# A change to a kernel

A Trainium2 kernel in Tile. Each change is traced through the code before it is run; then its result is given, and at the end why.

## The inputs

From the reference program:

~~~python
D_MODEL = 1024
BATCH = 1
SEQ = 2048
DEPTH = 1
CHUNK = 64
N_MIXERS = 2
N_POOL_LAYERS = (DEPTH + N_MIXERS - 1) // N_MIXERS
N_GLA_LAYERS = DEPTH // N_MIXERS
POOL_WIDTH = D_MODEL
POOL_WINDOWS = (2, 4, 8, 16)
POOL_GROUPS = len(POOL_WINDOWS)
POOL_GROUP_DIM = POOL_WIDTH // POOL_GROUPS
GLA_HEADS = 4
GLA_KEY_WIDTH = D_MODEL // 2
GLA_VALUE_WIDTH = D_MODEL
GLA_HEAD_K = GLA_KEY_WIDTH // GLA_HEADS
GLA_HEAD_V = GLA_VALUE_WIDTH // GLA_HEADS
GLA_GATE_RANK = 16
GLA_GATE_NORMALIZER = 16.0
GLA_IN_WIDTH = 2 * GLA_KEY_WIDTH + 2 * GLA_VALUE_WIDTH + GLA_GATE_RANK
RMS_EPS = 1e-6
GRID_W = 64
NA_W = D_MODEL // 2
NA_HEAD_DIM = 64
NA_HEADS = NA_W // NA_HEAD_DIM
NA_KH = 8
NA_KW = 16
ML_W = D_MODEL // 2
ML_HEADS = 4
ML_HEAD_DIM = ML_W // ML_HEADS
MIX_W = NA_W + ML_W
ML_CHUNK = 64
CONV_W = 5
EPS = 1e-6
IN_SPLITS = (NA_W,) * 4 + (ML_W,) * 5 + (ML_HEADS,) * 4
IN_W = 4 * NA_W + 5 * ML_W + 4 * ML_HEADS
_drawn_inputs = setup_inputs
def setup_inputs(seed=0):
    out = dict(first_inputs(seed))
    for name, value in second_inputs(seed + 1).items():
        if name != "x":
            out[name + "_2"] = value
    return out
def setup_inputs(seed=0):
    import zlib
    import numpy as np
    out = dict(_drawn_inputs(seed))
    spreads = {}
    factors = {'norm_w': 3.917,
     'pool_group_b': 5.295,
     'final_norm_w': 2.858,
     'b_ada_2': 4.042,
     'norm_w_2': 2.854,
     'conv_b_2': 64.0,
     'rpb_2': 8.0,
     'ml_norm_w_2': 3.64}
    for name, (base, spread) in spreads.items():
        noise = np.random.default_rng([zlib.crc32(name.encode()), seed]).standard_normal(out[name].shape)
        drawn = base * np.exp(spread * noise) if base else spread * noise
        out[name] = __import__('jax').numpy.asarray(drawn.astype(out[name].dtype))
    for name, factor in factors.items():
        out[name] = (out[name] * factor).astype(out[name].dtype)
    return out
~~~

## The kernel

This version passes the check below. Parts that the changes do not touch are left out, as marked.

~~~python
from contextlib import ExitStack, contextmanager
import numpy as np
import concourse.bass as bass
from concourse import mybir
F32 = mybir.dt.float32
F32R = mybir.dt.float32r
I32 = mybir.dt.int32
AF = mybir.ActivationFunctionType
ALU = mybir.AluOpType
PSUM = bass.MemoryType.PSUM
DRAM = bass.MemoryType.DRAM
T = 2048
D = 1024
HT = 1024
NEG = -1.0e30
EPS = 1e-6
EMC = 4.0 * float(np.sqrt(128.0))
V_NW, V_GB, V_PS, V_FW, V_NW2, V_FN2 = 0, 8, 16, 24, 32, 40
V_BADA = 48
V_BIN = 72
V_CW = 96
V_CB = 136
V_MLN = 144
NV = 148
C_ID, C_MF, C_MB, C_CORR = 0, 128, 256, 384
C_CM = 384 + 64
NCST = C_CM + 80
CM_COLS = ([i * 128 for i in range(8)] + [1536 + i * 128 for i in range(4)]
           + [2048 + i * 128 for i in range(8)] + [4096 + i * 128 for i in range(4)])
CMQ, CMK, CMZ, CMM, CMY = 0, 4, 8, 12, 20
KR0 = (0, 4, 12, 20)
NKR = (12, 16, 16, 12)
KC0 = (0, 8, 24, 40)
KCW = (24, 32, 32, 24)
CC = (0, 1, 1, 2)
CCW = (24, 32, 24)
def body(nc, tc, a, out):
    ctx = ExitStack()
    def pool(name, **k):
        return ctx.enter_context(tc.tile_pool(name=name, **k))
    cp = pool("const", bufs=1)
    wp = pool("wts", bufs=2)
    dp = pool("dram", bufs=1, space=DRAM)
    pacc = pool("pacc", bufs=2, space=PSUM)
    pps = pool("pps", bufs=1, space=PSUM)
    def acc():
        return pacc.tile([128, 512], F32, name="acc", tag="acc")
    @contextmanager
    def prio(base):
        old = tc.cur_priority
        tc.cur_priority = base
        yield
        tc.cur_priority = old
    def ps(tag="ps"):
        return pps.tile([128, 512], F32, name="ps", tag=tag, bufs={"ps": 3, "nst": 2, "no": 1}[tag])
    vec = cp.tile([128, NV], F32, name="vec")
    nc.sync.dma_start(vec, a["vec"])
    cst = cp.tile([128, NCST], F32, name="cst")
    nc.sync.dma_start(cst, a["cst"])
    ident = cst[:, C_ID:C_ID + 128]
    ones = cp.tile([128, 128], F32, name="ones")
    nc.vector.memset(ones, 1.0)
    def col(c, n=1):
        return vec[:, c:c + n]
    d_wp = [dp.tile([128, 8, 128], F32, name=f"d_wp{j}") for j in range(8)]
    d_h = [[dp.tile([128, HT], F32, name=f"d_h{n}_{x}") for x in range(2)] for n in range(8)]
    d_qk = [dp.tile([128, T], F32, name=f"d_qk{i}") for i in range(8)]
    d_z = [[dp.tile([128, HT], F32, name=f"d_z{i}_{x}") for x in range(2)] for i in range(8)]
    d_ml = dp.tile([8, 128, T], F32, name="d_ml")
    d_nv = dp.tile([T, 512], F32, name="d_nv")
    d_vw = [dp.tile([32, KCW[x], 512], F32, name=f"d_vw{x}") for x in range(4)]
    d_mv = dp.tile([T, 512], F32, name="d_mv")
    d_mo = dp.tile([T, 512], F32, name="d_mo")
    d_r = [dp.tile([128, T], F32, name=f"d_r{i}") for i in range(4)]
    d_rm = dp.tile([4, 128, T], F32, name="d_rm")
    d_h1 = [dp.tile([128, 512], F32, name=f"d_h1_{c}") for c in range(16)]
    d_hs = dp.tile([T, 512], F32, name="d_hs")
    d_ui = dp.tile([128, 2, 128], F32, name="d_ui")
    d_f = [dp.tile([128, HT], F32, name=f"d_f{n}") for n in range(8)]
    d_dc = dp.tile([128, 1], F32, name="d_dc")
    d_ti = [dp.tile([8, 16, 23, CCW[x]], F32, name=f"d_ti{x}") for x in range(3)]
    d_tf = [dp.tile([8, 16, 15, CCW[x]], F32, name=f"d_tf{x}") for x in range(3)]
    mod = cp.tile([128, 24], F32, name="mod")
    cs = cp.tile([128, 8], F32, name="cs")
    def split(hi, lo, src):
        nc.scalar.copy(hi, src)
        nc.vector.tensor_tensor(out=lo, in0=src, in1=hi.bitcast(F32), op=ALU.subtract)
    def load_w(src, width=128, kparts=8):
        n = kparts * width
        raw = wp.tile([128, n], F32, name="wraw", tag="wraw", bufs=1)
        nc.sync.dma_start(raw, src)
        w = wp.tile([128, 2, kparts, width], F32R, name="whl", tag="whl")
        split(w[:, 0].rearrange("p k n -> p (k n)"), w[:, 1].rearrange("p k n -> p (k n)"), raw)
        return w
    def proj_ko(w, xs):
        ps_ = [acc(), acc()]
        for k in range(8):
            for b in range(2):
                s = slice(b * 512, b * 512 + 512)
                nc.tensor.matmul(ps_[b], w[:, 0, k], xs[k][:, 0, s], start=(k == 0), stop=False)
                nc.tensor.matmul(ps_[b], w[:, 0, k], xs[k][:, 1, s], start=False, stop=False)
                nc.tensor.matmul(ps_[b], w[:, 1, k], xs[k][:, 0, s], start=False, stop=(k == 7))
        return [(ps_[b], slice(b * 512, b * 512 + 512)) for b in range(2)]
    def proj_cm(w, xs):
        for b in range(2):
            p = acc()
            s = slice(b * 512, b * 512 + 512)
            for k in range(8):
                nc.tensor.matmul(p, w[:, 0, k], xs[k][:, 0, s], start=(k == 0), stop=False)
                nc.tensor.matmul(p, w[:, 0, k], xs[k][:, 1, s], start=False, stop=False)
                nc.tensor.matmul(p, w[:, 1, k], xs[k][:, 0, s], start=False, stop=(k == 7))
            yield p, s
    def rsqrt(pool_, v, shape, tag, last=None):
        y = pool_.tile(shape, F32, name=tag + "y", tag=tag + "y")
        t = pool_.tile(shape, F32, name=tag + "t", tag=tag + "t")
        yi = y.bitcast(I32)
        nc.vector.tensor_scalar(out=yi, in0=v.bitcast(I32), scalar1=1, scalar2=None, op0=ALU.logical_shift_right)
        nc.vector.tensor_scalar(out=yi, in0=yi, scalar1=-1.0, scalar2=float(0x5F3759DF), op0=ALU.mult, op1=ALU.add)
        for it in range(3):
            nc.vector.scalar_tensor_tensor(out=t, in0=y, scalar=-0.5, in1=y, op0=ALU.mult, op1=ALU.mult)
            nc.vector.tensor_tensor(out=t, in0=t, in1=v, op=ALU.mult)
            nc.vector.scalar_tensor_tensor(out=last if (last is not None and it == 2) else y, in0=t, scalar=1.5,
                                           in1=y, op0=ALU.add, op1=ALU.mult)
        return y if last is None else last
    def token_sums(sq, n=8):
        p = acc()
        for b in range(n):
            nc.tensor.matmul(p[:, b:b + 1], sq[:, b * 128:b * 128 + 128], ones[:, 0:1], start=True, stop=True)
        return p[:, 0:n]
    def bcast(pool_, r, dst, n=8):
        for b0 in range(0, n, 4):
            p = acc()
            for b in range(b0, b0 + 4):
                dg = pool_.tile([128, 128], F32, name="dg", tag="dg")
                nc.vector.tensor_scalar(out=dg, in0=ident, scalar1=r[:, b:b + 1], scalar2=None, op0=ALU.mult)
                nc.tensor.matmul(p[:, (b - b0) * 128:(b - b0) * 128 + 128], ones, dg, start=True, stop=True)
            nc.scalar.copy(dst[:, b0 * 128:b0 * 128 + 512], p)
    def fold(g):
        u = [bigt(), bigt()]
        gw = bigt(512).rearrange("p (c n) -> p c n", c=2)
        for c in range(2):
            nc.sync.dma_start(u[c], a["uT"][g * 2 + c])
            nc.sync.dma_start(gw[:, c], a["gw"][g * 2 + c])
        st = [bigt().rearrange("p (k n) -> p k n", n=256) for _ in range(2)]
        for k2 in range(4):
            p = ps()
            for kk in range(2):
                k = k2 * 2 + kk
                for c in range(2):
                    nc.tensor.matmul(p[:, kk * 256:kk * 256 + 256], u[c][:, k * 128:k * 128 + 128], gw[:, c],
                                     start=(c == 0), stop=(c == 1))
            nc.vector.tensor_copy(st[k2 // 2][:, (k2 % 2) * 2:(k2 % 2) * 2 + 2].rearrange("p k n -> p (k n)"), p)
        for c in range(2):
            for x in range(2):
                nc.sync.dma_start(d_wp[g * 2 + c][:, 4 * x:4 * x + 4], st[x][:, :, c * 128:c * 128 + 128])
    def ada_start(ct):
        nc.sync.dma_start(ct, bass.AP(tensor=a["c"].tensor, offset=0, ap=[[0, 128], [1, D]]))
        nc.scalar.activation(out=ct, in_=ct, func=AF.Silu)
    def ada_rows(j, ct, w):
        nc.sync.dma_start(w, a["wada"][j])
        nc.vector.tensor_tensor_reduce(out=w, in0=w, in1=ct, scale=1.0, scalar=0.0, op0=ALU.mult,
                                       op1=ALU.add, accum_out=mod[:, j:j + 1])
    def ada_end():
        nc.vector.tensor_tensor(out=mod, in0=mod, in1=col(V_BADA, 24), op=ALU.add)
        nc.vector.scalar_tensor_tensor(out=cs, in0=mod[:, 8:16], scalar=1.0, in1=col(V_NW2, 8), op0=ALU.add, op1=ALU.mult)
        nc.vector.tensor_tensor(out=cs, in0=cs, in1=col(V_FW, 8), op=ALU.mult)
    def tables(x, tb):
        if True:
            W = CCW[x]
            m0 = (0, 24, 56)[x]
            tv = tb[:, 0:23 * W].rearrange("p (a b) -> p a b", b=W)
            sh = (0, -8, -8)[x]
            for h in range(8):
                nc.sync.dma_start(tv[h * 16:h * 16 + 16, 4:19],
                                  bass.AP(tensor=a["rpb"].tensor, offset=16 + sh + 465 * h, ap=[[1, 16], [31, 15], [1, W]]))
            mk = cst[:, C_CM + m0:C_CM + m0 + W]
            nc.gpsimd.tensor_tensor(out=tv[:, 4:19], in0=tv[:, 4:19],
                                    in1=mk[:, None, :].to_broadcast([128, 15, W]), op=ALU.add)
            nc.sync.dma_start(d_tf[x].rearrange("h q r c -> (h q) (r c)"), tv[:, 4:19].rearrange("p a b -> p (a b)"))
            for r0, r1 in ((0, 7), (15, 23)):
                nc.gpsimd.memset(tv[:, r0:r1], NEG)
            nc.sync.dma_start(d_ti[x].rearrange("h q r c -> (h q) (r c)"), tv.rearrange("p a b -> p (a b)"))
    ap = pool("act", bufs=8)
    big = pool("big", bufs=5)
    def act_tile(dt=F32R):
        return ap.tile([128, 2, HT], dt, name="act", tag="act")
    def bigt(n=HT):
        return big.tile([128, HT + 16], F32, name="big", tag="big")[:, 0:n]
    tc.cur_priority = 1000000
    r1c = [cp.tile([128, 8], F32, name=f"r1c{x}") for x in range(2)]
    rrc = [cp.tile([128, 8], F32, name=f"rrc{x}") for x in range(2)]
    def h2_half(hf, rrb):
        bcast(cp, rrc[hf], rrb)
        hs = []
        for k in range(8):
            h = bigt()
            nc.sync.dma_start(h, d_h[k][hf])
            nc.vector.scalar_tensor_tensor(out=h, in0=h, scalar=cs[:, k:k + 1], in1=rrb, op0=ALU.mult, op1=ALU.mult)
            x = act_tile()
            sh = mod[:, k:k + 1]
            if k % 2 == 0:
                nc.scalar.activation(out=x[:, 0], in_=h, func=AF.Identity, bias=sh)
                nc.vector.scalar_tensor_tensor(out=x[:, 1], in0=h, scalar=sh, in1=x[:, 0].bitcast(F32),
                                               op0=ALU.add, op1=ALU.subtract)
            else:
                nc.scalar.activation(out=h, in_=h, func=AF.Identity, bias=sh)
                nc.scalar.copy(x[:, 0], h)
                nc.gpsimd.tensor_tensor(out=x[:, 1], in0=h, in1=x[:, 0].bitcast(F32), op=ALU.subtract)
            hs.append(x)
        return hs
    with tc.tile_pool(name="b1y", bufs=8) as yp, tc.tile_pool(name="b1", bufs=1) as bp:
        halo = bp.tile([128, 8, 16], F32, name="halo")
        nc.vector.memset(halo, 0.0)
        for hf in range(2):
            t0 = hf * HT
            xs = []
            ssq = bp.tile([128, HT], F32, name="ssq", tag="ssq")
            for k in range(8):
                xr = bigt()
                nc.sync.dma_start(xr, a["xT"][k][:, t0:t0 + HT])
                x = act_tile()
                nc.vector.tensor_scalar(out=x[:, 0], in0=xr, scalar1=col(V_NW + k), scalar2=None, op0=ALU.mult)
                nc.vector.scalar_tensor_tensor(out=x[:, 1], in0=xr, scalar=col(V_NW + k), in1=x[:, 0].bitcast(F32),
                                               op0=ALU.mult, op1=ALU.subtract)
                if k == 0:
                    nc.scalar.activation(out=ssq, in_=xr, func=AF.Square)
                else:
                    nc.scalar.activation(out=xr, in_=xr, func=AF.Square)
                    nc.gpsimd.tensor_tensor(out=ssq, in0=ssq, in1=xr, op=ALU.add)
                xs.append(x)
            p = token_sums(ssq)
            v = bp.tile([128, 8], F32, name="v8", tag="v8")
            nc.vector.tensor_scalar(out=v, in0=p, scalar1=1.0 / D, scalar2=EPS, op0=ALU.mult, op1=ALU.add)
            r = rsqrt(bp, v, [128, 8], "rs8")
            rbc = bp.tile([128, HT], F32, name="rbc", tag="rbc")
            bcast(bp, r, rbc)
            ys = []
            if hf == 0:
                fold(0)
            for j in range(8):
                g = j // 2
                if hf == 0 and j % 2 == 1 and g < 3:
                    fold(g + 1)
                if hf == 1:
                    if j == 0:
                        ct = bp.tile([128, HT], F32, name="ct", tag="ssq")
                        ada_start(ct)
                    for jj in range(3 * j, 3 * j + 3):
                        ada_rows(jj, ct, bigt())
                elif 1 <= j <= 3:
                    tables(j - 1, bigt())
                w = load_w(a["wgate"][j])
                sg = bp.tile([128, HT], F32, name="sg", tag="sg")
                for p, s in proj_cm(w, xs):
                    nc.vector.tensor_tensor(out=sg[:, s], in0=p, in1=rbc[:, s], op=ALU.mult)
                nc.scalar.activation(out=sg, in_=sg, func=AF.Silu)
                w = load_w(d_wp[j].rearrange("p a b -> p (a b)"))
                zt = bp.tile([128, 16 + HT], F32, name="zt", tag="zt", bufs=2)
                nc.gpsimd.tensor_copy(zt[:, 0:16], halo[:, j])
                for p, s in proj_cm(w, xs):
                    nc.vector.tensor_tensor(out=zt[:, 16 + s.start:16 + s.stop], in0=p, in1=rbc[:, s], op=ALU.mult)
                if hf == 0:
                    nc.gpsimd.tensor_copy(halo[:, j], zt[:, HT:HT + 16])
                win = 2 << g
                prev = zt
                for i in range(g + 1):
                    c0 = 16 - (win - (2 << i))
                    s = bp.tile([128, 16 + HT], F32, name="wsum", tag="wsum", bufs=2)
                    sh = 1 << i
                    nc.vector.tensor_tensor(out=s[:, c0:], in0=prev[:, c0:], in1=prev[:, c0 - sh:16 + HT - sh], op=ALU.add)
                    prev = s
                if hf == 0:
                    nc.vector.tensor_tensor(out=prev[:, 16:16 + win - 1], in0=prev[:, 16:16 + win - 1],
                                            in1=cst[:, C_CORR + 16 * g:C_CORR + 16 * g + win - 1], op=ALU.mult)
                pz = bigt()
                nc.vector.scalar_tensor_tensor(out=pz, in0=prev[:, 16:], scalar=1.0 / win, in1=zt[:, 16:],
                                               op0=ALU.mult, op1=ALU.subtract)
                nc.vector.scalar_tensor_tensor(out=pz, in0=pz, scalar=col(V_GB + j), in1=sg, op0=ALU.add, op1=ALU.mult)
                y = yp.tile([128, 2, HT], F32R, name="y", tag="y")
                nc.scalar.activation(out=y[:, 0], in_=pz, func=AF.Identity, scale=col(V_PS + j))
                nc.vector.scalar_tensor_tensor(out=y[:, 1], in0=pz, scalar=col(V_PS + j), in1=y[:, 0].bitcast(F32),
                                               op0=ALU.mult, op1=ALU.subtract)
                ys.append(y)
            if hf == 1:
                ada_end()
            ss1 = bp.tile([128, HT], F32, name="ss1", tag="ss1")
            ss2 = bp.tile([128, HT], F32, name="ss2", tag="rbc")
            for n in range(8):
                xr = bp.tile([128, 16 + HT], F32, name="xr", tag="zt", bufs=2)[:, 0:HT]
                nc.sync.dma_start(xr, a["xT"][n][:, t0:t0 + HT])
                w = load_w(a["wpo"][n])
                h = bp.tile([128, 16 + HT], F32, name="h", tag="wsum", bufs=2)[:, 0:HT]
                for p, s in proj_cm(w, ys):
                    nc.vector.tensor_tensor(out=h[:, s], in0=p, in1=xr[:, s], op=ALU.add)
                nc.sync.dma_start(d_h[n][hf], h)
                for s_, sc, sq in ((ss1, 1.0, xr), (ss2, col(V_FW + n), h)):
                    if n == 0:
                        nc.scalar.activation(out=s_, in_=h, func=AF.Square, scale=sc)
                    else:
                        nc.scalar.activation(out=sq, in_=h, func=AF.Square, scale=sc)
                        nc.gpsimd.tensor_tensor(out=s_, in0=s_, in1=sq, op=ALU.add)
            p = token_sums(ss1)
            v = bp.tile([128, 8], F32, name="v8", tag="v8")
            nc.vector.tensor_scalar(out=v, in0=p, scalar1=1.0 / D, scalar2=EPS, op0=ALU.mult, op1=ALU.add)
            r1 = r1c[hf]
            rsqrt(bp, v, [128, 8], "rs8", last=r1)
            p = token_sums(ss2)
            v = bp.tile([128, 8], F32, name="v8", tag="v8")
            nc.vector.tensor_tensor(out=v, in0=r1, in1=r1, op=ALU.mult)
            nc.vector.tensor_tensor(out=v, in0=p, in1=v, op=ALU.mult)
            nc.vector.tensor_scalar(out=v, in0=v, scalar1=1.0 / D, scalar2=EPS, op0=ALU.mult, op1=ALU.add)
            r2 = rsqrt(bp, v, [128, 8], "rs8")
            nc.vector.tensor_tensor(out=rrc[hf], in0=r1, in1=r2, op=ALU.mult)
        with prio(2000000):
            hs0 = h2_half(0, bp.tile([128, HT], F32, name="rrb", tag="sg"))
    mix = ExitStack()
    one = mix.enter_context(tc.tile_pool(name="one", bufs=1))
    nap1 = mix.enter_context(tc.tile_pool(name="na", bufs=2))
    mlp = mix.enter_context(tc.tile_pool(name="ml", bufs=2))
    carry = one.tile([128, 8, 4], F32, name="carry")
    nc.vector.memset(carry, 0.0)
    gt = one.tile([128, 2, 128], F32, name="gt")
    def cm_chunk(hf, hs, i, proj=proj_cm):
        b = col(V_BIN + i)
        pr = proj(load_w(a["wcm"][i]), hs)
        t0 = hf * HT
        if i < CMZ:
            st = bigt()
            for p, s in pr:
                if i < CMK:
                    nc.vector.tensor_scalar(out=st[:, s], in0=p, scalar1=b, scalar2=0.125, op0=ALU.add, op1=ALU.mult)
                else:
                    nc.scalar.activation(out=st[:, s], in_=p, func=AF.Identity, bias=b)
            nc.sync.dma_start(d_qk[i][:, t0:t0 + HT], st)
        elif i < CMM or i >= CMY:
            j = i - CMZ if i < CMM else 4 + i - CMY
            st = bigt()
            th = bigt()
            for p, s in pr:
                nc.scalar.activation(out=st[:, s], in_=p, func=AF.Identity, bias=b)
            nc.scalar.activation(out=th, in_=st, func=AF.Tanh, scale=0.5)
            nc.vector.scalar_tensor_tensor(out=st, in0=th, scalar=1.0, in1=st, op0=ALU.add, op1=ALU.mult)
            nc.sync.dma_start(d_z[j][hf], st)
        else:
            j = i - CMM
            n = HT + 4
            u = bigt(n if hf == 0 else n + 2)
            if hf == 0:
                nc.gpsimd.memset(u[:, 0:2], 0.0)
                o, no = 2, HT - 2
            else:
                nc.gpsimd.tensor_copy(u[:, 0:4], carry[:, j])
                nc.gpsimd.memset(u[:, HT + 4:HT + 6], 0.0)
                o, no = 4, HT + 2
            for p, s in pr:
                nc.scalar.activation(out=u[:, o + s.start:o + s.stop], in_=p, func=AF.Identity, bias=b)
            if hf == 0:
                nc.gpsimd.tensor_copy(carry[:, j], u[:, HT - 2:HT + 2])
            y = bigt(no)
            nc.vector.tensor_scalar(out=y, in0=u[:, 0:no], scalar1=col(V_CW + j), scalar2=col(V_CB + j),
                                    op0=ALU.mult, op1=ALU.add)
            for t in range(1, 5):
                nc.vector.scalar_tensor_tensor(out=y, in0=u[:, t:t + no], scalar=col(V_CW + 8 * t + j), in1=y,
                                               op0=ALU.mult, op1=ALU.add)
            nc.scalar.activation(out=u[:, 0:no], in_=y, func=AF.Tanh, scale=0.5)
            nc.vector.scalar_tensor_tensor(out=y, in0=u[:, 0:no], scalar=1.0, in1=y, op0=ALU.add, op1=ALU.mult)
            t0 = 0 if hf == 0 else HT - 2
            nc.sync.dma_start(d_ml[j][:, t0:t0 + no], y)
    TMOFF = (0, 256, 512, 768, 1040, 1296)
    def tm_chunk(hf, hs, i):
        wd = 272 if i == 3 else 256
        ws = [load_w(a[f"wtm{i}"][kh], wd, 4) for kh in range(2)]
        bb = one.tile([128, 272], F32, name="btm", tag="btm", bufs=1)
# ... lines 374 to 402 left out
    def na_pair(rb, hp, nap, nb, stag):
# ... lines 404 to 408 left out
        for hh in range(2):
            kraw = nap.tile([128, 1024], F32, name="kraw", tag="naraw", bufs=nb["naraw"])
            src = d_qk[CMK + hp][hh * 64:hh * 64 + 64, kr0 * 64:kr0 * 64 + nk]
            nc.sync.dma_start(kraw[:, 0:nk], bass.AP(tensor=src.tensor, offset=src.offset, ap=[[0, 2], [T, 64], [1, nk]]))
            qraw = nap.tile([128, 1024], F32, name="qraw", tag="naraw", bufs=nb["naraw"])
            src = d_qk[hp][hh * 64:hh * 64 + 64, rb * 512:rb * 512 + 512]
            nc.sync.dma_start(qraw[:, 0:512], bass.AP(tensor=src.tensor, offset=src.offset, ap=[[0, 2], [T, 64], [1, 512]]))
            kt = nap.tile([128, 1024], F32R, name="kt", tag="kt", bufs=nb["kt"])
# ... lines 417 to 419 left out
            qt = nap.tile([128, 2, 4, 8, 16], F32R, name="qt", tag="qt", bufs=nb["qt"])
# ... lines 421 to 426 left out
        ot = nap.tile([128, 8, 64], F32, name="ot", tag="ot", bufs=1)
        for cb in range(4):
            W = KCW[cb]
# ... lines 430 to 432 left out
            vraw = nap.tile([128, 4, 128], F32, name="vraw", tag="vraw", bufs=1)
# ... lines 434 to 436 left out
            vt = nap.tile([128, 2, 4, 128], F32R, name="vt", tag="vt", bufs=nb["vt"])
# ... lines 438 to 440 left out
            for hh in range(2):
                h = 2 * hp + hh
                bt = nap.tile([128, 512], F32, name="bt", tag="bt", bufs=nb["bt"])
# ... lines 444 to 462 left out
                sm = nap.tile([128, 4], F32, name="sm", tag="sm", bufs=4)
# ... lines 464 to 470 left out
                tp = ps("nst")
                tt = nap.tile([128, 2, 4, 128], F32R, name="tt", tag="tt", bufs=nb["tt"])
# ... lines 473 to 488 left out
    cols = [one.tile([128, 128], F32, name=f"gcol{i}") for i in range(3)]
    dec = one.tile([128, 128], F32, name="dec")
    Cst = [one.tile([128, 4, 129], F32, name=f"C{dr}") for dr in range(2)]
    v1 = [one.tile([128, 4, 129], F32, name=f"v1_{dr}") for dr in range(2)]
# ... lines 493 to 495 left out
    def ml_gates():
        if True:
            room = [mlp.tile([128, HT], F32, name="mlg", tag=t, bufs=2) for t in ("mqk", "ui", "ui")]
            used = [0]
            def t_(n, w=128, p_=128):
                k, o = divmod(used[0], HT)
                if o + w > HT:
                    k, o = k + 1, 0
                used[0] = k * HT + o + w
                return room[k][0:p_, o:o + w]
# ... lines 506 to 546 left out
            def rev(ap_):
                return bass.AP(tensor=ap_.tensor, offset=ap_.offset + 127, ap=[list(ap_.ap[0]), [-1, 128]])
            def nat(dst, fn):
                fn(dst[0:64], lambda t: t[0:64])
                fn(rev(dst[64:128]), lambda t: t[64:128])
# ... lines 552 to 567 left out
    def ml_step(dr, c, i):
        t0 = c * 128
        def rid(h):
            return dr * 64 + h * 16 + i
        qk = mlp.tile([128, 8, 128], F32, name="mqk", tag="mqk", bufs=2)
# ... lines 573 to 576 left out
        ui = mlp.tile([128, 4, 2, 128], F32, name="ui", tag="ui", bufs=2)
# ... lines 578 to 591 left out
        pp = mlp.tile([128, 4, 128], F32, name="pp", tag="pp", bufs=2)
        nc.vector.tensor_tensor(out=pp, in0=s.rearrange("p (h t) -> p h t", h=4), in1=ub, op=ALU.mult)
        ks = mlp.tile([128, 4, 128], F32, name="ks", tag="ks", bufs=2)
        nc.scalar.copy(ks.rearrange("p a b -> p (a b)"), kt)
        wv = mlp.tile([128, 4, 129], F32, name="wv", tag="wv", bufs=2)
# ... lines 597 to 616 left out
        d2 = mlp.tile([128, 4], F32, name="d2", tag="d2", bufs=2)
# ... lines 618 to 624 left out
        hs = mlp.tile([128, 512], F32, name="hs", tag="hs", bufs=2)
        first = i < 8
        if not first:
            h1 = mlp.tile([128, 512], F32, name="h1", tag="h1", bufs=1)
# ... lines 629 to 638 left out
    def ml_finish(c2):
        t0 = c2 * 256
# ... lines 641 to 645 left out
        mv = one.tile([128, 8, 2], F32, name="mv", tag="mv", bufs=2)
        hv = hs.rearrange("p c (h e) -> p (c h) e", e=128)
        for x in range(8):
            stt = one.tile([128, 6], F32, name="bst", tag="bst", bufs=4)
            nc.vector.bn_stats(out=stt, in_=hv[:, x])
            nc.vector.bn_aggr(out=mv[:, x], in_=stt)
        vr = one.tile([128, 8], F32, name="vr", tag="vr", bufs=2)
# ... lines 653 to 665 left out
        ys = []
# ... lines 667 to 680 left out
    def out_half(hf, ys, fins):
        r1b = one.tile([128, HT], F32, name="r1b", tag="r1b")
        bcast(cp, r1c[hf], r1b)
        ss = one.tile([128, HT], F32, name="fss", tag="fss")
        fin = []
        for n in range(8):
            hr = one.tile([128, HT], F32, name="hr", tag="hr", bufs=3)
            nc.sync.dma_start(hr, d_h[n][hf])
            nc.vector.scalar_tensor_tensor(out=hr, in0=hr, scalar=col(V_FW + n), in1=r1b, op0=ALU.mult, op1=ALU.mult)
            f = fins[n] if fins else hr
            for p, s in proj_cm(load_w(a["wout"][n]), ys):
                nc.vector.scalar_tensor_tensor(out=f[:, s], in0=p, scalar=mod[:, 16 + n:17 + n], in1=hr[:, s],
                                               op0=ALU.mult, op1=ALU.add)
            if fins is None:
                nc.sync.dma_start(d_f[n], f)
            if n == 0:
                nc.scalar.activation(out=ss, in_=f, func=AF.Square)
            else:
                nc.scalar.activation(out=hr, in_=f, func=AF.Square)
                nc.gpsimd.tensor_tensor(out=ss, in0=ss, in1=hr, op=ALU.add)
            fin.append(f)
        p = token_sums(ss)
        v = one.tile([128, 8], F32, name="fv8", tag="fv8")
        nc.vector.tensor_scalar(out=v, in0=p, scalar1=1.0 / D, scalar2=EPS, op0=ALU.mult, op1=ALU.add)
        r = rsqrt(one, v, [128, 8], "frs")
        rb_ = one.tile([128, HT], F32, name="rb_", tag="rb_")
        bcast(cp, r, rb_)
        for n in range(8):
            f = fin[n]
            if fins is None:
                f = one.tile([128, HT], F32, name="hr", tag="hr", bufs=3)
                nc.sync.dma_start(f, d_f[n])
            nc.vector.scalar_tensor_tensor(out=f, in0=f, scalar=col(V_FN2 + n), in1=rb_, op0=ALU.mult, op1=ALU.mult)
            nc.sync.dma_start(out[n][:, hf * HT:hf * HT + HT], f)
    def p2_main(hf, hs):
        cm_chunk(hf, hs, CMM, proj_ko)
        tm_chunk(hf, hs, 3)
        tm_chunk(hf, hs, 2)
        for i in range(CMM + 1, CMY):
            cm_chunk(hf, hs, i)
        for hp in range(4):
            cm_chunk(hf, hs, CMK + hp)
            cm_chunk(hf, hs, CMQ + hp)
        tm_chunk(hf, hs, 0)
        tm_chunk(hf, hs, 1)
        for x in range(4):
            nc.gpsimd.dma_start(d_vw[x][hf * 16:hf * 16 + 16],
                                d_nv[hf * HT:hf * HT + HT].rearrange("(r c) e -> r c e", c=64)[:, KC0[x]:KC0[x] + KCW[x]])
    def p2_fill(hf, hs):
        tm_chunk(hf, hs, 4)
        tm_chunk(hf, hs, 5)
        for i in list(range(CMZ, CMM)) + list(range(CMY, CMY + 4)):
            cm_chunk(hf, hs, i, proj_ko if i == CMY + 3 else proj_cm)
    with prio(2000000):
        p2_main(0, hs0)
    with prio(6000000):
        p2_fill(0, hs0)
    with prio(3000000):
        hs1 = h2_half(1, bigt())
        p2_main(1, hs1)
    with prio(6500000):
        p2_fill(1, hs1)
    nb1 = dict(naraw=2, kt=2, qt=2, vt=2, bt=3, tt=2)
    with prio(2500000):
        for hp in range(4):
            na_pair(0, hp, nap1, nb1, "nst")
    with prio(3400000):
        ml_gates()
    with prio(3500000):
        for i in range(16):
            ml_step(0, i, i)
            ml_step(1, 15 - i, i)
            if i % 4 == 1:
                na_pair(1, i // 4, nap1, nb1, "nst")
    mix.close()
    one = pool("fone", bufs=1)
    with tc.tile_pool(name="na2", bufs=2) as nap2:
        nb2 = dict(naraw=3, kt=3, qt=3, vt=3, bt=4, tt=3)
        with prio(7000000):
            for rb in (2, 3):
                for hp in range(4):
                    na_pair(rb, hp, nap2, nb2, "ps")
    with prio(6800000):
        for c2 in (0, 1, 2, 3, 7, 6, 5, 4):
            ml_finish(c2)
    y2p = pool("y2", bufs=8)
    tc.cur_priority = 7500000
    ys = y_half(0, lambda k: act_tile())
    ys1 = y_half(1, lambda k: y2p.tile([128, 2, HT], F32R, name="y2", tag="y2"))
    with prio(7600000):
        out_half(0, ys, None)
    tc.cur_priority = 8000000
    ft = [act_tile(F32) for _ in range(4)]
    out_half(1, ys1, [ft[n // 2][:, n % 2] for n in range(8)])
    ctx.close()
def lay(inp):
    f = lambda k: np.asarray(inp[k])
    c_ = np.ascontiguousarray
    o = {}
    o["xT"] = c_(f("x")[0].T.reshape(8, 128, T))
    W = f("pool_in_w")[0]
    ch = lambda w: c_(w.reshape(8, 128, w.shape[1] // 128, 128).transpose(2, 1, 0, 3).reshape(-1, 128, 1024))
    o["uT"] = c_(W[:, :D].T.reshape(8, 128, D))
    o["gw"] = c_(f("pool_group_w")[0].reshape(8, 128, 256))
    o["wgate"] = ch(W[:, D:])
    o["wpo"] = ch(f("pool_out_w")[0])
    wi = f("w_in_2")[0]
    o["wcm"] = ch(np.concatenate([wi[:, c:c + 128] for c in CM_COLS], axis=1))
# ... lines 789 to 826 left out
def kernel(**inputs):
    import concourse.bacc as _bacc
    import concourse.tile as _tile
    from concourse.bass_utils import run_bass_kernel_spmd as _run
    nc = _bacc.Bacc("TRN2", target_bir_lowering=False, num_devices=1)
    arrays = lay(inputs)
    a = {k: nc.dram_tensor(k, v.shape, F32, kind="ExternalInput").ap() for k, v in arrays.items()}
    out = nc.dram_tensor("outT", (8, 128, T), F32, kind="ExternalOutput").ap()
    with _tile.TileContext(nc, schedule_with_timeline_sim=True) as tc:
        body(nc, tc, a, out)
    r = _run(nc, [arrays], core_ids=[0])
    return np.ascontiguousarray(np.asarray(r.results[0]["outT"]).reshape(D, T).T)[None]
~~~

## The check

Each version is built for the chip and then run in the instruction-level simulator with its race detector on. The run must end, and the outputs must be finite and agree with the reference within bounds. A version can fail by a data race, a semaphore race, a deadlock, NaN or inf, wrong values, a read of memory that it has not written, or a refusal by the build. The simulator fills memory that was never written with NaN and refuses most reads of bytes that still belong to an earlier tile. Tile gives a tile its slot at its first write; tiles of one tag take their slots in the order in which the code first writes them, while other ready work may be reordered; a deadlock over slots is found when the kernel is built.

## Change 1, to the kernel above

~~~diff
--- before.py
+++ after.py
@@ -101,9 +101,9 @@
                 nc.tensor.matmul(ps_[b], w[:, 0, k], xs[k][:, 1, s], start=False, stop=False)
                 nc.tensor.matmul(ps_[b], w[:, 1, k], xs[k][:, 0, s], start=False, stop=(k == 7))
         return [(ps_[b], slice(b * 512, b * 512 + 512)) for b in range(2)]
-    def proj_cm(w, xs):
+    def proj_cm(w, xs, tag=None):
         for b in range(2):
-            p = acc()
+            p = ps(tag) if tag else acc()
             s = slice(b * 512, b * 512 + 512)
             for k in range(8):
                 nc.tensor.matmul(p, w[:, 0, k], xs[k][:, 0, s], start=(k == 0), stop=False)
@@ -122,10 +122,12 @@
             nc.vector.scalar_tensor_tensor(out=last if (last is not None and it == 2) else y, in0=t, scalar=1.5,
                                            in1=y, op0=ALU.add, op1=ALU.mult)
         return y if last is None else last
-    def token_sums(sq, n=8):
+    def token_sums(*sq, n=8):
         p = acc()
         for b in range(n):
-            nc.tensor.matmul(p[:, b:b + 1], sq[:, b * 128:b * 128 + 128], ones[:, 0:1], start=True, stop=True)
+            for x, q in enumerate(sq):
+                nc.tensor.matmul(p[:, b:b + 1], q[:, b * 128:b * 128 + 128], ones[:, 0:1], start=(x == 0),
+                                 stop=(x == len(sq) - 1))
         return p[:, 0:n]
     def bcast(pool_, r, dst, n=8):
         for b0 in range(0, n, 4):
@@ -190,7 +192,6 @@
     r1c = [cp.tile([128, 8], F32, name=f"r1c{x}") for x in range(2)]
     rrc = [cp.tile([128, 8], F32, name=f"rrc{x}") for x in range(2)]
     def h2_half(hf, rrb):
-        bcast(cp, rrc[hf], rrb)
         hs = []
         for k in range(8):
             h = bigt()
@@ -211,94 +212,41 @@
     with tc.tile_pool(name="b1y", bufs=8) as yp, tc.tile_pool(name="b1", bufs=1) as bp:
         halo = bp.tile([128, 8, 16], F32, name="halo")
         nc.vector.memset(halo, 0.0)
-        for hf in range(2):
-            t0 = hf * HT
+        def x_tiles(hf):
             xs = []
-            ssq = bp.tile([128, HT], F32, name="ssq", tag="ssq")
+            sums = [bp.tile([128, HT], F32, name="ssq", tag="ssq"), bp.tile([128, HT], F32, name="ssq2", tag="sg")][:2 - hf]
             for k in range(8):
-                xr = bigt()
-                nc.sync.dma_start(xr, a["xT"][k][:, t0:t0 + HT])
                 x = act_tile()
-                nc.vector.tensor_scalar(out=x[:, 0], in0=xr, scalar1=col(V_NW + k), scalar2=None, op0=ALU.mult)
+                if hf == 0:
+                    raw = yp.tile([128, 2, HT], F32, name="xraw", tag="y")
+                    xr, sq = raw[:, 0], raw[:, 1]
+                else:
+                    xr = sq = bigt()
+                nc.sync.dma_start(xr, a["xT"][k][:, hf * HT:hf * HT + HT])
+                if hf == 0 and k % 2 == 1:
+                    nc.scalar.activation(out=x[:, 0], in_=xr, func=AF.Copy, scale=col(V_NW + k))
+                else:
+                    nc.vector.tensor_scalar(out=x[:, 0], in0=xr, scalar1=col(V_NW + k), scalar2=None, op0=ALU.mult)
                 nc.vector.scalar_tensor_tensor(out=x[:, 1], in0=xr, scalar=col(V_NW + k), in1=x[:, 0].bitcast(F32),
                                                op0=ALU.mult, op1=ALU.subtract)
-                if k == 0:
+                ssq = sums[k % len(sums)]
+                if k < len(sums):
                     nc.scalar.activation(out=ssq, in_=xr, func=AF.Square)
                 else:
-                    nc.scalar.activation(out=xr, in_=xr, func=AF.Square)
-                    nc.gpsimd.tensor_tensor(out=ssq, in0=ssq, in1=xr, op=ALU.add)
+                    nc.scalar.activation(out=sq, in_=xr, func=AF.Square)
+                    eng = nc.vector if k % len(sums) == 1 else nc.gpsimd
+                    eng.tensor_tensor(out=ssq, in0=ssq, in1=sq, op=ALU.add)
                 xs.append(x)
-            p = token_sums(ssq)
+            return xs, sums
+        def x_norm(sums):
+            p = token_sums(*sums)
             v = bp.tile([128, 8], F32, name="v8", tag="v8")
             nc.vector.tensor_scalar(out=v, in0=p, scalar1=1.0 / D, scalar2=EPS, op0=ALU.mult, op1=ALU.add)
             r = rsqrt(bp, v, [128, 8], "rs8")
             rbc = bp.tile([128, HT], F32, name="rbc", tag="rbc")
             bcast(bp, r, rbc)
-            ys = []
-            if hf == 0:
-                fold(0)
-            for j in range(8):
-                g = j // 2
-                if hf == 0 and j % 2 == 1 and g < 3:
-                    fold(g + 1)
-                if hf == 1:
-                    if j == 0:
-                        ct = bp.tile([128, HT], F32, name="ct", tag="ssq")
-                        ada_start(ct)
-                    for jj in range(3 * j, 3 * j + 3):
-                        ada_rows(jj, ct, bigt())
-                elif 1 <= j <= 3:
-                    tables(j - 1, bigt())
-                w = load_w(a["wgate"][j])
-                sg = bp.tile([128, HT], F32, name="sg", tag="sg")
-                for p, s in proj_cm(w, xs):
-                    nc.vector.tensor_tensor(out=sg[:, s], in0=p, in1=rbc[:, s], op=ALU.mult)
-                nc.scalar.activation(out=sg, in_=sg, func=AF.Silu)
-                w = load_w(d_wp[j].rearrange("p a b -> p (a b)"))
-                zt = bp.tile([128, 16 + HT], F32, name="zt", tag="zt", bufs=2)
-                nc.gpsimd.tensor_copy(zt[:, 0:16], halo[:, j])
-                for p, s in proj_cm(w, xs):
-                    nc.vector.tensor_tensor(out=zt[:, 16 + s.start:16 + s.stop], in0=p, in1=rbc[:, s], op=ALU.mult)
-                if hf == 0:
-                    nc.gpsimd.tensor_copy(halo[:, j], zt[:, HT:HT + 16])
-                win = 2 << g
-                prev = zt
-                for i in range(g + 1):
-                    c0 = 16 - (win - (2 << i))
-                    s = bp.tile([128, 16 + HT], F32, name="wsum", tag="wsum", bufs=2)
-                    sh = 1 << i
-                    nc.vector.tensor_tensor(out=s[:, c0:], in0=prev[:, c0:], in1=prev[:, c0 - sh:16 + HT - sh], op=ALU.add)
-                    prev = s
-                if hf == 0:
-                    nc.vector.tensor_tensor(out=prev[:, 16:16 + win - 1], in0=prev[:, 16:16 + win - 1],
-                                            in1=cst[:, C_CORR + 16 * g:C_CORR + 16 * g + win - 1], op=ALU.mult)
-                pz = bigt()
-                nc.vector.scalar_tensor_tensor(out=pz, in0=prev[:, 16:], scalar=1.0 / win, in1=zt[:, 16:],
-                                               op0=ALU.mult, op1=ALU.subtract)
-                nc.vector.scalar_tensor_tensor(out=pz, in0=pz, scalar=col(V_GB + j), in1=sg, op0=ALU.add, op1=ALU.mult)
-                y = yp.tile([128, 2, HT], F32R, name="y", tag="y")
-                nc.scalar.activation(out=y[:, 0], in_=pz, func=AF.Identity, scale=col(V_PS + j))
-                nc.vector.scalar_tensor_tensor(out=y[:, 1], in0=pz, scalar=col(V_PS + j), in1=y[:, 0].bitcast(F32),
-                                               op0=ALU.mult, op1=ALU.subtract)
-                ys.append(y)
-            if hf == 1:
-                ada_end()
-            ss1 = bp.tile([128, HT], F32, name="ss1", tag="ss1")
-            ss2 = bp.tile([128, HT], F32, name="ss2", tag="rbc")
-            for n in range(8):
-                xr = bp.tile([128, 16 + HT], F32, name="xr", tag="zt", bufs=2)[:, 0:HT]
-                nc.sync.dma_start(xr, a["xT"][n][:, t0:t0 + HT])
-                w = load_w(a["wpo"][n])
-                h = bp.tile([128, 16 + HT], F32, name="h", tag="wsum", bufs=2)[:, 0:HT]
-                for p, s in proj_cm(w, ys):
-                    nc.vector.tensor_tensor(out=h[:, s], in0=p, in1=xr[:, s], op=ALU.add)
-                nc.sync.dma_start(d_h[n][hf], h)
-                for s_, sc, sq in ((ss1, 1.0, xr), (ss2, col(V_FW + n), h)):
-                    if n == 0:
-                        nc.scalar.activation(out=s_, in_=h, func=AF.Square, scale=sc)
-                    else:
-                        nc.scalar.activation(out=sq, in_=h, func=AF.Square, scale=sc)
-                        nc.gpsimd.tensor_tensor(out=s_, in0=s_, in1=sq, op=ALU.add)
+            return rbc
+        def h_norm(hf, ss1, ss2):
             p = token_sums(ss1)
             v = bp.tile([128, 8], F32, name="v8", tag="v8")
             nc.vector.tensor_scalar(out=v, in0=p, scalar1=1.0 / D, scalar2=EPS, op0=ALU.mult, op1=ALU.add)
@@ -311,8 +259,100 @@
             nc.vector.tensor_scalar(out=v, in0=v, scalar1=1.0 / D, scalar2=EPS, op0=ALU.mult, op1=ALU.add)
             r2 = rsqrt(bp, v, [128, 8], "rs8")
             nc.vector.tensor_tensor(out=rrc[hf], in0=r1, in1=r2, op=ALU.mult)
+        def gate(hf, j, xs, rbc, pr=None):
+            sg = bp.tile([128, HT], F32, name="sg", tag="sg" if hf == 1 or j % 2 == 0 else "ssq")
+            for p, s in pr or proj_cm(load_w(a["wgate"][j]), xs):
+                nc.vector.tensor_tensor(out=sg[:, s], in0=p, in1=rbc[:, s], op=ALU.mult)
+            nc.scalar.activation(out=sg, in_=sg, func=AF.Silu)
+            return sg
+        def pooled(hf, j, xs, rbc, sg):
+            g = j // 2
+            w = load_w(d_wp[j].rearrange("p a b -> p (a b)"))
+            zt = bp.tile([128, 16 + HT], F32, name="zt", tag="zt", bufs=2)
+            nc.gpsimd.tensor_copy(zt[:, 0:16], halo[:, j])
+            for p, s in proj_cm(w, xs):
+                nc.vector.tensor_tensor(out=zt[:, 16 + s.start:16 + s.stop], in0=p, in1=rbc[:, s], op=ALU.mult)
+            if hf == 0:
+                nc.gpsimd.tensor_copy(halo[:, j], zt[:, HT:HT + 16])
+            win = 2 << g
+            prev = zt
+            for i in range(g + 1):
+                c0 = 16 - (win - (2 << i))
+                s = bp.tile([128, 16 + HT], F32, name="wsum", tag="wsum", bufs=2)
+                sh = 1 << i
+                nc.vector.tensor_tensor(out=s[:, c0:], in0=prev[:, c0:], in1=prev[:, c0 - sh:16 + HT - sh], op=ALU.add)
+                prev = s
+            if hf == 0:
+                nc.vector.tensor_tensor(out=prev[:, 16:16 + win - 1], in0=prev[:, 16:16 + win - 1],
+                                        in1=cst[:, C_CORR + 16 * g:C_CORR + 16 * g + win - 1], op=ALU.mult)
+            pz = bigt()
+            nc.vector.scalar_tensor_tensor(out=pz, in0=prev[:, 16:], scalar=1.0 / win, in1=zt[:, 16:],
+                                           op0=ALU.mult, op1=ALU.subtract)
+            nc.vector.scalar_tensor_tensor(out=pz, in0=pz, scalar=col(V_GB + j), in1=sg, op0=ALU.add, op1=ALU.mult)
+            y = yp.tile([128, 2, HT], F32R, name="y", tag="y")
+            nc.scalar.activation(out=y[:, 0], in_=pz, func=AF.Identity, scale=col(V_PS + j))
+            nc.vector.scalar_tensor_tensor(out=y[:, 1], in0=pz, scalar=col(V_PS + j), in1=y[:, 0].bitcast(F32),
+                                           op0=ALU.mult, op1=ALU.subtract)
+            return y
+        def h_chunk(hf, n, ys, ss1, ss2):
+            xr = bp.tile([128, 16 + HT], F32, name="xr", tag="zt", bufs=2)[:, 0:HT]
+            nc.sync.dma_start(xr, a["xT"][n][:, hf * HT:hf * HT + HT])
+            w = load_w(a["wpo"][n])
+            h = bp.tile([128, 16 + HT], F32, name="h", tag="wsum", bufs=2)[:, 0:HT]
+            for p, s in proj_cm(w, ys):
+                nc.vector.tensor_tensor(out=h[:, s], in0=p, in1=xr[:, s], op=ALU.add)
+            nc.sync.dma_start(d_h[n][hf], h)
+            for s_, sc, sq in ((ss1, 1.0, xr), (ss2, col(V_FW + n), h)):
+                if n == 0:
+                    nc.scalar.activation(out=s_, in_=h, func=AF.Square, scale=sc)
+                else:
+                    nc.scalar.activation(out=sq, in_=h, func=AF.Square, scale=sc)
+                    nc.gpsimd.tensor_tensor(out=s_, in0=s_, in1=sq, op=ALU.add)
+        w0 = load_w(a["wgate"][0])
+        xs, sums = x_tiles(0)
+        pr0 = proj_ko(w0, xs)
+        fold(0)
+        pr1 = proj_cm(load_w(a["wgate"][1]), xs, "nst")
+        rbc = x_norm(sums)
+        sgs = [gate(0, 0, xs, rbc, pr0), gate(0, 1, xs, rbc, pr1)]
+        ys = []
+        for j in range(8):
+            if j % 2 == 0 and j < 6:
+                fold(j // 2 + 1)
+            if j % 2 == 1 and j < 6:
+                tables(j // 2, bigt())
+            ys.append(pooled(0, j, xs, rbc, sgs[j]))
+            if j < 6:
+                sgs.append(gate(0, j + 2, xs, rbc))
+        ss1 = bp.tile([128, HT], F32, name="ss1", tag="ss1")
+        ss2 = bp.tile([128, HT], F32, name="ss2", tag="sg")
+        for n in range(8):
+            h_chunk(0, n, ys, ss1, ss2)
+            if n == 0:
+                xs, sums = x_tiles(1)
+            if n == 5:
+                rbc = x_norm(sums)
+        ys = []
+        for j in range(8):
+            if j == 0:
+                ct = bp.tile([128, HT], F32, name="ct", tag="ssq")
+                ada_start(ct)
+            for jj in range(3 * j, 3 * j + 3):
+                ada_rows(jj, ct, bigt())
+            sg = gate(1, j, xs, rbc)
+            if j == 0:
+                h_norm(0, ss1, ss2)
+            ys.append(pooled(1, j, xs, rbc, sg))
+        ada_end()
+        rrb = bp.tile([128, HT], F32, name="rrb", tag="sg")
+        bcast(cp, rrc[0], rrb)
+        ss1 = bp.tile([128, HT], F32, name="ss1", tag="ss1")
+        ss2 = bp.tile([128, HT], F32, name="ss2", tag="rbc")
+        for n in range(8):
+            h_chunk(1, n, ys, ss1, ss2)
+        h_norm(1, ss1, ss2)
         with prio(2000000):
-            hs0 = h2_half(0, bp.tile([128, HT], F32, name="rrb", tag="sg"))
+            hs0 = h2_half(0, rrb)
     mix = ExitStack()
     one = mix.enter_context(tc.tile_pool(name="one", bufs=1))
     nap1 = mix.enter_context(tc.tile_pool(name="na", bufs=2))
@@ -736,7 +776,9 @@
     with prio(6000000):
         p2_fill(0, hs0)
     with prio(3000000):
-        hs1 = h2_half(1, bigt())
+        rrb = bigt()
+        bcast(cp, rrc[1], rrb)
+        hs1 = h2_half(1, rrb)
         p2_main(1, hs1)
     with prio(6500000):
         p2_fill(1, hs1)
~~~

### Trace

1. The diff, hunk by hunk.
   - `proj_cm` gains `tag`; its PSUM tile comes from `ps(tag)` or from `acc()`.
   - `token_sums(*sq, n=8)` accumulates several SBUF tiles into one column of an `acc` bank.
   - `h2_half` loses its `bcast`; callers now make it.
   - The first-half loop is replaced by `x_tiles`, `x_norm`, `h_norm`, `gate`, `pooled` and `h_chunk`. Tags: `ssq`, `sg`, `rbc`, `y`, `act`, `big`, `zt`, `wsum`, `ss1`.
   - A new driver starts with `pr0 = proj_ko(w0, xs)`, then `fold(0)`, a `proj_cm` on `"nst"`, `x_norm`, and two gates. The second half is interleaved with the `h_chunk`s of the first.
   - `rrb` is made by `bcast` before `h_chunk(1, ...)`, and from a `bigt()` for half 1.

2. `proj_cm` with `tag="nst"`. It is a generator, so `pr1 = proj_cm(load_w(...), xs, "nst")` runs `load_w` at once but issues no matmul until `gate(0, 1)` iterates. Then b=0 and b=1 take the two `nst` banks. `whl` has two slots: `w0` and the weights of gate 1. The next `load_w` is in `pooled(0, 0)`, after both gates, so the weights themselves fit. PSUM in all is 2 (`acc`) + 3 + 2 + 1 = 8 banks, unchanged.

3. `token_sums(ssq, ssq2)`. For b=0: matmul with start into column 0, then matmul without start into column 0; then b=1. Could the next start spoil column 0? The Trainium skill's PSUM page says `first_mm` clears written-bits of the bank, not data, and column 0 is already complete when column 1 starts. TensorE matmuls complete in program order. Every group closes before the next opens, so the sums hold.

4. `x_tiles(0)`. `raw` tiles take the eight `y` slots, k=0..7, each written by DMA in half 0 and by Square in half 1. `sums` are `ssq` (k even) and `ssq2` in tag `sg` (k odd). k=0 and k=1 write them first, k=2 adds on gpsimd, k=3 on vector, k=7 on vector. All operands are SBUF. `AF.Copy` with a [128,1] scale is a per-partition scale operand, which ScalarE takes. For hf=1 the second tile is created and sliced away, never written, so it takes no slot.

5. `acc` slots at the start of the driver. `pacc = pool("pacc", bufs=2, space=PSUM)`, and `acc()` always uses tag `acc`.
   - `pr0 = proj_ko(w0, xs)` is a plain function: `ps_ = [acc(), acc()]` and the 48 matmuls are emitted at once. These are acc tiles 1 and 2, and they fill both slots.
   - `fold(0)` uses `ps()`, tag `ps`, so it takes no `acc`.
   - `x_norm(sums)` calls `token_sums`, whose `p = acc()` is acc tile 3.
   - `bcast(bp, r, rbc)` needs acc tiles 4 and 5.
   - `gate(0, 0, xs, rbc, pr0)` reads tiles 1 and 2: `nc.vector.tensor_tensor(out=sg[:, s], in0=p, in1=rbc[:, s], op=ALU.mult)`.

6. Can tile 3 get a slot? Tile 1 is released after its last reader, the gate multiply for columns 0:512; tile 2 after the one for 512:1024. Both multiplies read `rbc`. `rbc` is written by `nc.scalar.copy(dst[...], p)` in `bcast`, from tiles 4 and 5. Those hold products of `r`, which comes from `v`, which comes from `p` of `token_sums`: tile 3. So tile 3 waits for tile 1 or 2, tile 1 waits for `rbc`, and `rbc` waits for tile 3. The cycle is complete.

7. Does reordering open it? Tiles of one tag are first written in code order, so tile 3 cannot go ahead of tiles 1 and 2. Even if it did, the gate needs `rbc`, while `proj_ko` would still hold whatever it took. The `nst` banks serve only `pr1`; nothing moves `token_sums` or `bcast` there. Is there another reader that frees tile 1 early? No: `pr0` is passed to `gate` alone. The question closes as a cycle that exists on every schedule.

8. Tag `sg` (one buffer) in the first half. `ssq2` is read by `token_sums`, then `sgs[0]` takes `sg`, `sgs[1]` takes `ssq`, `sgs[2]` takes `sg` after `pooled(0, 0)` has read `sgs[0]`. In the middle, `gate(0, 5)` is traced after `pooled(0, 3)`, so `ssq` is free. `ss2` in tag `sg` follows `sgs[6]`, read in `pooled(0, 6)`. All of this closes.

9. Tag `sg` in the second half. `ss2 = bp.tile(..., tag="sg")` holds the first-half squares until `token_sums(ss2)` in `h_norm(0, ...)`. But `sg = gate(1, j, xs, rbc)` at j=0 comes first and also takes `sg`. Its two `acc` tiles can be emptied only by a write into `sg`, which waits for `ss2`. `h_norm(0)` needs an `acc` tile for `token_sums(ss1)`, later in tag order, and another for `ss2`. Both banks are held by the gate's results. This is a second cycle of the same kind, reached only if the first were absent.

10. Remaining places.
   - `act`: `x_tiles(1)` is traced after `h_chunk(0, 0)`; the old eight are last read by `pooled(0, 7)`, traced earlier.
   - `y`: `pooled(0, j)` reuses raw slots whose readers precede; `pooled(1, j)` follows `h_chunk(0, 7)`.
   - `rbc`: the second is written at n=5, after `pooled(0, 7)`; `ss2` of half 1 takes it after `pooled(1, 7)`.
   - `fold(g)`: `d_wp[0..1]` by `fold(0)`, `d_wp[2..3]` by `fold(1)` at j=0, `d_wp[6..7]` by `fold(3)` at j=4, all before use. `tables` runs with 0, 1, 2 at j=1, 3, 5.
   - `halo[:, j]` is written in half 0 and read in half 1.
   - `rrb` in tag `sg` is filled after `pooled(1, 7)` from `rrc[0]`, which `h_norm(0)` wrote, and no later `sg` tile competes. Half 1's `rrb` is filled before `h2_half` reads it.
   - `y_half` is left out, so its way of calling `token_sums` cannot be checked.

11. Weighing. No operand, index or value among the printed lines was found wrong. The first fault met is the slot cycle of step 6: two `acc` banks held by `pr0` until `rbc` exists, and `rbc` needing a third `acc` tile from a two-slot pool. It is certain on every schedule, and the cycle of step 9 stands behind it. A cycle over slots is found when the kernel is built, so the forecast is a deadlock there.

Verdict before the run: it deadlocks (chance of passing: 2 in 100).

### Result

The version deadlocked.

~~~text
DeadlockException: Deadlock detected!
Tile zt_810 (needed by I-811, InstTensorCopy from kernel.py::272) is waiting for a slot of tag 'zt' (without tag= or offset=, a tile's tag is its name) of pool 'b1' (bufs=2); all of that tag's slots are held by zt_503, zt_645.
Tile acc_342 (needed by I-343, InstMatmult from kernel.py::129) is waiting for a slot of tag 'acc' (without tag= or offset=, a tile's tag is its name) of pool 'pacc' (bufs=2); all of that tag's slots are held by acc_250, acc_251.
Tile wraw_710 (needed by I-711, InstDMACopy from kernel.py::91) is waiting for a slot of tag 'wraw' (without tag= or offset=, a tile's tag is its name) of pool 'wts' (bufs=1); all of that tag's slots are held by wraw_640.
Tile whl_642 (needed by I-643, InstTensorCopy from kernel.py::86) is waiting for a slot of tag 'whl' (without tag= or offset=, a tile's tag is its name) of pool 'wts' (bufs=2); all of that tag's slots are held by whl_500, whl_570.
If the tiles on a line above must be live at the same time, raise bufs= for their tag or give some of them another tag.
  line 877, in kernel: with _tile.TileContext(nc, schedule_with_timeline_sim=True) as tc:
~~~

## Trying a fix

Steps 5 and 6 found it: `acc_250` and `acc_251` are `pr0`, and `acc_342`, first written at line 129, is `token_sums`' third tile. The normalisation needs banks outside `acc`; tag `ps` supplies them. Step 9's cycle is mended by moving `h_norm(0, ss1, ss2)` ahead of the gate.

~~~diff
--- before.py
+++ after.py
@@ -123,6 +123,6 @@
                                            in1=y, op0=ALU.add, op1=ALU.mult)
         return y if last is None else last
-    def token_sums(*sq, n=8):
-        p = acc()
+    def token_sums(*sq, n=8, tag=None):
+        p = ps(tag) if tag else acc()
         for b in range(n):
             for x, q in enumerate(sq):
@@ -130,7 +130,7 @@
                                  stop=(x == len(sq) - 1))
         return p[:, 0:n]
-    def bcast(pool_, r, dst, n=8):
+    def bcast(pool_, r, dst, n=8, tag=None):
         for b0 in range(0, n, 4):
-            p = acc()
+            p = ps(tag) if tag else acc()
             for b in range(b0, b0 + 4):
                 dg = pool_.tile([128, 128], F32, name="dg", tag="dg")
@@ -240,10 +240,10 @@
             return xs, sums
         def x_norm(sums):
-            p = token_sums(*sums)
+            p = token_sums(*sums, tag="ps")
             v = bp.tile([128, 8], F32, name="v8", tag="v8")
             nc.vector.tensor_scalar(out=v, in0=p, scalar1=1.0 / D, scalar2=EPS, op0=ALU.mult, op1=ALU.add)
             r = rsqrt(bp, v, [128, 8], "rs8")
             rbc = bp.tile([128, HT], F32, name="rbc", tag="rbc")
-            bcast(bp, r, rbc)
+            bcast(bp, r, rbc, tag="ps")
             return rbc
         def h_norm(hf, ss1, ss2):
@@ -340,7 +340,7 @@
             for jj in range(3 * j, 3 * j + 3):
                 ada_rows(jj, ct, bigt())
-            sg = gate(1, j, xs, rbc)
             if j == 0:
                 h_norm(0, ss1, ss2)
+            sg = gate(1, j, xs, rbc)
             ys.append(pooled(1, j, xs, rbc, sg))
         ada_end()
~~~

The three normalisation tiles follow `fold(0)` in the three `ps` banks, which its copies empty without `rbc`; so `rbc` is finished while `pr0` keeps both `acc` banks. `ss2` is read before the second half's first `sg` write. PSUM stays at eight banks. The other printed tags release in code order. What remains is a fault hidden behind the deadlock, such as a left-out call of `token_sums` or the scaled `AF.Copy`; that risk is modest. Chance of passing: 85 in 100.

The patched version passed the check.

The pass shows that the patch removes the build deadlock. Moving `h_norm` does not touch the cycle over `pr0`, so the sums and the broadcast on `ps` are what open it. `acc_342` is the third tile of tag `acc`, and the only one that `token_sums` takes in `x_norm`. Banks outside `acc` were not the only way: tracing `x_norm(sums)` before `pr0 = proj_ko(w0, xs)` would also open the cycle but would give up the order that the change set out to make; that was not run. The patched version was not run on a chip. The patch cures the fault. Moving `h_norm(0, ss1, ss2)` gives up the change's placing of the first second-half gate ahead of that norm. That hunk was not run alone, so the pass does not prove that step 9's cycle needed it. Putting `h_norm`'s sums on `ps` is another place to mend.

## Why change 1 failed

The check gives the rule that tiles of one tag are first written in code order; besides, a tile keeps its slot until its last use is done. Before the change each half took every `acc` tile of `token_sums(ssq)` and `bcast(bp, r, rbc)` before `proj_cm` took one for a gate, so no norm had to wait for a bank that its own projection held. The message's lines on `zt`, `wraw` and `whl` name tiles of the later `pooled` and `gate` calls, which wait behind the cycle over `acc`.

On a chip. The build stops while the instructions are being ordered, so no program exists and nothing reaches a chip.

The trace in hindsight. The forecast was right. Steps 5 and 6 decided it, and the message confirms their count up to the third tile. Step 4 is false in one detail: for k=0 and k=1 the Square writes `ssq` and `ssq2`, so half 1 of those two `raw` tiles is never written; nothing reads it, so the forecast is not affected. Step 1 speaks of the first-half loop, but the removed `for hf in range(2)` ran both halves. Step 7's word that the `nst` banks serve only `pr1` holds for this driver; `na_pair` takes `ps("nst")` later. Step 10 takes it as given that left-out `y_half` calls `token_sums`, which is a guess.

Step 9 named a second cycle over `sg` and `acc`, which no run showed. The patched version lacks its conditions, since `h_norm(0, ss1, ss2)` now reads `ss2` before `gate(1, 0)` asks for the slot. The runs settle only the first cycle.

To carry over. When work is moved ahead of a value without which its tiles cannot be released, count the slots of each tag that it holds until that value exists. Then check that the slots left in those tags suffice for computing the value, here the norm's own sums and broadcasts.
